# A change to a kernel

A Trainium2 kernel in Tile. Each change is traced through the code before it is run; then its result is given, and at the end why.

## The inputs

From the reference program:

~~~python
D_MODEL = 1024
BATCH = 1
SEQ = 256
DEPTH = 2
PLE_DIM = 256
D_FF = 2816
D_RNN = D_MODEL
RNN_BLOCKS = 16
RNN_BW = D_RNN // RNN_BLOCKS
CONV_W = 4
RG_C = 8.0
N_HEADS = 8
HEAD_DIM = 128
D_ATTN = N_HEADS * HEAD_DIM
Q_BLOCK = 128
N_IN = 2 * D_RNN + 3 * D_ATTN + N_HEADS + 2 * D_MODEL
EPS = 1e-6
GRID_W = 64
CTX_LEN = 256
CONV_WIDTH = 31
CONV_PAD = (CONV_WIDTH - 1) // 2
N_Q_HEADS = 16
N_KV_HEADS = 4
HEAD_DIM_2 = 64
WINDOW = 128
BLOCK = 128
ROPE_BASE = 10000.0
NORM_EPS = 1e-6
N_MOD = 9
N_CONV_LAYERS = (DEPTH + 1) // 2
N_ATTN_LAYERS = DEPTH // 2
Q_DIM = N_Q_HEADS * HEAD_DIM_2
KV_DIM = N_KV_HEADS * HEAD_DIM_2
_drawn_inputs = setup_inputs
def setup_inputs(seed=0):
    out = dict(first_inputs(seed))
    for name, value in second_inputs(seed + 1).items():
        if name != "x":
            out[name + "_2"] = value
    return out
def setup_inputs(seed=0):
    import zlib
    import numpy as np
    out = dict(_drawn_inputs(seed))
    spreads = {}
    factors = {'merge_b': 8.0,
     'rg_ba': 24.613,
     'rg_bx': 8.0,
     'q_norm': 5.802,
     'k_norm': 6.455,
     'ple_norm': 4.62,
     'ple_b_gate': 8.0,
     'conv_pw1_b_2': 8.0,
     'conv_dw_b_2': 5.441,
     'conv_ln_g_2': 2.688,
     'conv_ln_b_2': 7.131,
     'conv_pw2_b_2': 4.57,
     'attn_sink_2': 8.0}
    for name, (base, spread) in spreads.items():
        noise = np.random.default_rng([zlib.crc32(name.encode()), seed]).standard_normal(out[name].shape)
        drawn = base * np.exp(spread * noise) if base else spread * noise
        out[name] = __import__('jax').numpy.asarray(drawn.astype(out[name].dtype))
    for name, factor in factors.items():
        out[name] = (out[name] * factor).astype(out[name].dtype)
    return out
~~~

## The kernel

This version passes the check below. Parts that the changes do not touch are left out, as marked.

~~~python
import math
from contextlib import ExitStack, nullcontext
import numpy as np
import concourse.bass as bass
from concourse import mybir
from concourse._compat import with_exitstack
F32 = mybir.dt.float32
F32R = mybir.dt.float32r
BF16 = mybir.dt.bfloat16
AF = mybir.ActivationFunctionType
ALU = mybir.AluOpType
AX = mybir.AxisListType
PSUM = bass.MemoryType.PSUM
P = 128
D = 1024
KT = 8
S = 256
FF = 2816
FT = 22
EPS = 1e-6
NEG = -1.0e30
# ... lines 22 to 40 stand in the diff
NBIG = 13
ULEN = S + 2 * CPAD
_VSPEC = []
for _l in range(2):
    _VSPEC += [
        (f"ffn1_norm{_l}", 8), (f"mix_norm{_l}", 8), (f"merge_b{_l}", 16), (f"conv_w{_l}", 32),
        (f"conv_b{_l}", 8), (f"rg_ba{_l}", 8), (f"rg_bx{_l}", 8), (f"q_norm{_l}", 1),
        (f"k_norm{_l}", 1), (f"f_b{_l}", 1), (f"ffn2_norm{_l}", 8), (f"ple_norm{_l}", 8),
        (f"ple_b{_l}", 8),
    ]
_VSPEC += [("lam", 16), ("final_norm", 8), ("final_g", 8), ("c", 8), ("c_ctx", 8)]
_VSPEC += [(f"norm_g{_l}", 24) for _l in range(2)]
_VSPEC += [("pw1_b", 16), ("dw_w", 248), ("dw_b", 8), ("ln_g", 8), ("ln_b", 8), ("pw2_b", 8), ("sink", 16)]
# ... lines 54 to 60 left out
_CSPEC = [("ident", 128), ("tri", 128), ("triT", 128), ("sel", 32), ("oneh", 8), ("rot", 128), ("cos", 256), ("sin", 256)]
# ... lines 62 to 66 left out
def _constants():
# ... lines 68 to 82 left out
    inv = (10000.0 ** (-(np.arange(16, dtype=np.float32)) / np.float32(16))).astype(np.float32)
# ... lines 84 to 141 left out
        for nm, src_i, src_o in (("a", "ffn1_w_in", "ffn1_w_out"), ("b", "ffn2_w_in", "ffn2_w_out")):
            out[f"fi_{nm}{l}"] = _lay_ffin(a[src_i][l])
            out[f"fo_{nm}{l}"] = _lay_ffout(a[src_o][l])
        for nm, src_i, src_o in (("c", "ffn1_wi_2", "ffn1_wo_2"), ("d", "ffn2_wi_2", "ffn2_wo_2")):
# ... lines 146 to 155 left out
        for j, nm in enumerate(("rg_wa", "rg_wx")):
# ... lines 157 to 180 left out
def tile_body(ctx, tc, I, out, stop=None, dbg=None):
    nc = tc.nc
    V, A, G, T = nc.vector, nc.scalar, nc.gpsimd, nc.tensor
    cp = ctx.enter_context(tc.tile_pool(name="cp", bufs=1))
    wp = ctx.enter_context(tc.tile_pool(name="wp", bufs=WB))
    big = ctx.enter_context(tc.tile_pool(name="big", bufs=NBIG))
    tp = ctx.enter_context(tc.tile_pool(name="tp", bufs=2))
    sp = ctx.enter_context(tc.tile_pool(name="sp", bufs=8))
    pm = ctx.enter_context(tc.tile_pool(name="pm", bufs=4, space=PSUM))
    pst = ctx.enter_context(tc.tile_pool(name="pst", bufs=3, space=PSUM))
    pad = ctx.enter_context(tc.tile_pool(name="pad", bufs=1, space=PSUM))
    uid = [0]
    def nm(s):
        uid[0] += 1
        return f"{s}_{uid[0]}"
    X = cp.tile([P, KT, 2 * S], F32, tag="X", name="X")
    vec = cp.tile([P, NVS], F32, tag="vec", name="vec")
    ones = cp.tile([P, P], F32, tag="ones", name="ones")
    V.memset(ones, 1.0)
    nc.sync.dma_start(vec[:, 0:8], I["vec"][:, 0:8])
    raw0 = wp.tile([P, 2048], F32, tag="wraw", name="wraw0", bufs=2)
    for h in range(2):
        for k in range(4 * h, 4 * h + 4, 2):
            nc.sync.dma_start(X[:, k : k + 2, 0:S], I["x0"][:, k : k + 2, :])
        nc.sync.dma_start(raw0[:, h * 1024 : (h + 1) * 1024], I["fi_a0"][0, :, h * 1024 : (h + 1) * 1024])
    def vc(n, j=0, w=1):
# ... lines 207 to 212 stand in the diff
    tri = cp.tile([P, P], BF16, tag="trib", name="trib")
    triT = cp.tile([P, P], BF16, tag="triTb", name="triTb")
    oneh = cp.tile([40, 8], F32R, tag="onehr", name="onehr")
    def constants():
        nc.sync.dma_start(vec[:, 8:], I["vec"][:, 8:NVS])
        t = bigt([P, NC_])
        nc.sync.dma_start(t, I["cst"])
        c = lambda n: t[:, COFF[n][0] : COFF[n][0] + COFF[n][1]]
        V.tensor_copy(ident, c("ident"))
        V.tensor_copy(sel, c("sel"))
        V.tensor_copy(identb, c("ident"))
        V.tensor_copy(tri, c("tri"))
# ... lines 225 to 227 left out
    class Chunk:
        def __init__(self, src, E=2048, raw=None):
            if raw is None:
                raw = wp.tile([P, 2048], F32, tag="wraw", name=nm("wraw"), bufs=2)
                newest[0] = nc.sync.dma_start(raw[:, :E], src).ins
            self.p = []
            for o in range(0, E, 1024):
                e = min(1024, E - o)
                hi = wp.tile([P, 1024], F32R, tag="whi", name=nm("whi"))
                lo = wp.tile([P, 1024], F32R, tag="wlo", name=nm("wlo"))
                A.copy(hi[:, :e], raw[:, o : o + e])
                V.tensor_sub(lo[:, :e], raw[:, o : o + e], hi[:, :e])
                self.p.append((hi, lo))
# ... lines 241 to 244 left out
    load = Chunk
    def mm3(o, wh, wl, xh, xl, start, stop):
        T.matmul(o, wh, xh, start=start, stop=False)
        T.matmul(o, wh, xl, start=False, stop=False)
        newest[1] = T.matmul(o, wl, xh, start=False, stop=stop).ins
        return newest[1]
    def after(ins):
        return tc.issue_after(ins) if ins is not None else nullcontext()
    def ps(tag="mm"):
        pool = {"mm": pm, "st": pst, "ad": pad}[tag]
        return pool.tile([P, 512], F32, tag=tag, name=nm("ps" + tag))
    def tmp(w=S, tag=None, dt=F32, bufs=None):
        if tag is None:
            return tp.tile([P, w], dt, tag=f"t{w}", name=nm("tmp"), bufs=NT256 if w == S else NT512)
        return tp.tile([P, w], dt, tag=tag, name=nm("tmp"), bufs=bufs)
    def sm(w=2):
        return sp.tile([P, 8], F32, tag="sm", name=nm("sm"))[:, :w]
    def bigt(shape, dt=F32):
        n = 1
        for s_ in shape[1:]:
            n *= s_
        t = big.tile([P, 2048], dt, tag="big", name=nm("big"))[:, :n]
        if len(shape) == 3:
            t = t.rearrange("p (a b) -> p a b", a=shape[1])
        elif len(shape) == 4:
            t = t.rearrange("p (a b c) -> p a b c", a=shape[1], b=shape[2])
        return t
    class Sq:
        def __init__(self):
            self.n, self.last = 0, []
        def add(self, src):
            if self.n == 0:
                self.acc = tmp(S, "acc", bufs=4)
                G.tensor_tensor(out=self.acc, in0=src, in1=src, op=ALU.mult)
            elif self.n >= KT - 2:
                self.last.append(tmp())
                A.activation(self.last[-1], src, AF.Square)
            else:
                q = tmp()
                G.tensor_tensor(out=q, in0=src, in1=src, op=ALU.mult)
                G.tensor_tensor(out=self.acc, in0=self.acc, in1=q, op=ALU.add)
            self.n += 1
    def rs_cols(sq, inv, eps):
        p_ = ps("st")
        for i, q in enumerate([sq.acc] + sq.last):
# ... lines 290 to 300 stand in the diff
        for m in range(2):
            T.matmul(p_[:, m * P : (m + 1) * P], r[:, m : m + 1].to_broadcast([P, P]), ident, start=True, stop=True)
        R = tmp(S, "R")
        A.copy(R, p_[:, 0:S])
        return p_[:, 0:S], R
    def stt(o, a, s, b, op0, op1):
        V.scalar_tensor_tensor(o, a, s, b, op0, op1)
    def split(hi, lo, src):
        A.copy(hi, src)
        V.tensor_sub(lo, src, hi)
    class Pre:
        def __init__(self, gain):
            self.gain = gain
            self.h = None
        def add(self, n):
            if self.h is None:
                self.h = bigt([P, KT, S], F32R)
                self.l = bigt([P, KT, S], F32R)
                self.sq = Sq()
            x = X[:, n, 0:S]
            g = vc(self.gain, n)
            A.activation(self.h[:, n, :], x, AF.Copy, scale=g)
            stt(self.l[:, n, :], x, g, self.h[:, n, :], ALU.mult, ALU.subtract)
            self.sq.add(x)
        def done(self):
            self.r = rs_cols(self.sq, 1.0 / D, EPS)
            self.R = bcast(self.r)[1]
            self.Rb = self.R[:, None, :].to_broadcast([P, 2, S])
    def v2(ap):
        return ap.rearrange("p (a b) -> p a b", a=2)
# ... lines 331 to 336 left out
    def ffn1st(pre, fi, fo, after, hook, first=None):
# ... lines 338 to 350 left out
        for n in range(KT):
            b = ps()
            for r in range(2):
                W = load(I[fo][n, :, r * 11 * P : (r + 1) * 11 * P], 11 * P)
# ... lines 355 to 367 left out
        A.activation(t, ab, AF.Tanh, scale=1.0 / 32)
# ... lines 369 to 371 left out
        V.tensor_tensor(out=e, in0=e, in1=d, op=ALU.mult)
        for _ in range(4):
# ... lines 374 to 376 left out
        V.tensor_tensor(out=e, in0=e, in1=d, op=ALU.mult)
        atanh2(c2, e, t, d)
        V.tensor_scalar(d, lam, -1.0, 0.0, ALU.mult, ALU.max)
        V.tensor_tensor(out=c2, in0=c2, in1=d, op=ALU.add)
# ... lines 381 to 385 left out
        V.tensor_tensor(out=z, in0=w, in1=w, op=ALU.mult)
# ... lines 387 to 390 left out
    def mix(l, pre, after):
        pre.done()
        hh, hl, R, Rb, r = pre.h, pre.l, pre.R, pre.Rb, pre.r
        iv = sm()
        V.tensor_tensor(out=iv, in0=r, in1=r, op=ALU.mult)
# ... lines 396 to 405 left out
        pf = ps("st")
# ... lines 407 to 409 left out
        V.tensor_tensor(out=f1, in0=pf[:8, 0:S], in1=R[:8], op=ALU.mult)
        V.tensor_scalar(f1, f1, vec[:8, VOFF[f"f_b{l}"][0] : VOFF[f"f_b{l}"][0] + 1], None, ALU.add)
        stt(f2, f1, -1.0, f1, ALU.mult, ALU.max)
        A.activation(f2, f2, AF.Tanh, scale=0.5)
# ... lines 414 to 416 left out
        V.tensor_tensor(out=f2, in0=f2, in1=f3, op=ALU.mult)
        atanh2(f2, f2, f3, f4)
        V.tensor_scalar(f1, f1, 0.0, None, ALU.min)
        V.tensor_tensor(out=f2, in0=f2, in1=f1, op=ALU.subtract)
# ... lines 421 to 424 left out
        V.tensor_tensor(out=f3, in0=f1, in1=dc[0:8], op=ALU.subtract)
# ... lines 426 to 443 left out
            b = ps("st")
# ... lines 445 to 476 left out
        def qk(c, dst, gain):
# ... lines 478 to 490 left out
            pt = ps("st")
# ... lines 492 to 494 left out
            h0 = 2 * (c % 4)
# ... lines 496 to 515 left out
        def head(h):
            s = ps("st")
# ... lines 518 to 527 left out
            p_ = tmp(512)[:, 0 : 3 * P]
# ... lines 529 to 535 left out
            pt = ps("st")
# ... lines 537 to 556 left out
        def mgate(i, c):
# ... lines 558 to 560 left out
            for j in range(2):
                n = 2 * c + j
                A.activation(tg[i][:, n, :], t[:, j * S : (j + 1) * S], AF.Tanh, bias=hmb[:, i * 8 + n : i * 8 + n + 1], scale=0.5)
        for c in range(4):
            head(2 * c)
            mgate(0, c)
            lru_back(2 * c)
            head(2 * c + 1)
# ... lines 569 to 572 left out
        for c in range(4):
            b = gemm_pair(load(I[f"watt{l}"][c]), oh, ol)
            g = tg[1][:, 2 * c : 2 * c + 2, :].rearrange("p a b -> p (a b)")
            stt(g, g, 1.0, b, ALU.add, ALU.mult)
        mh = bigt([P, KT, S], F32R)
        ml = bigt([P, KT, S], F32R)
        for c in range(4):
            b = gemm_pair(load(I[f"wrnn{l}"][c]), yh, yl)
            g0 = tg[0][:, 2 * c : 2 * c + 2, :].rearrange("p a b -> p (a b)")
            g1 = tg[1][:, 2 * c : 2 * c + 2, :].rearrange("p a b -> p (a b)")
            stt(g0, g0, 1.0, b, ALU.add, ALU.mult)
            V.tensor_tensor(out=g0, in0=g0, in1=g1, op=ALU.add)
            split(mh[:, 2 * c : 2 * c + 2, :].rearrange("p a b -> p (a b)"), ml[:, 2 * c : 2 * c + 2, :].rearrange("p a b -> p (a b)"), g0)
        for c in range(4):
            b = gemm_pair(load(I[f"wo{l}"][c]), mh, ml)
            for j in range(2):
# ... lines 589 to 595 stand in the diff
        phl = bigt([P, 4, S], F32R)
        ph, pl = phl[:, 0:2, :], phl[:, 2:4, :]
        split(ph.rearrange("p a b -> p (a b)"), pl.rearrange("p a b -> p (a b)"), praw)
        hb = sp.tile([P, 8], F32, tag="hba", name=nm("hba"), bufs=1)
        V.tensor_scalar(hb, vc(f"ple_b{l}", 0, 8), 0.5, None, ALU.mult)
        W = load(I[f"pp{l}"])
        pj = bigt([P, KT, S])
        for c in range(4):
            q = ps()
            for j in range(2):
                for k in range(2):
                    mm3(q[:, j * S : (j + 1) * S], *W((2 * c + j) * 2 + k), ph[:, k, :], pl[:, k, :], k == 0, k == 1)
            A.copy(pj[:, 2 * c : 2 * c + 2, :].rearrange("p a b -> p (a b)"), q)
        for c in range(4):
            b = gemm_pair(load(I[f"pg{l}"][c]), pre.h, pre.l)
            t = tmp(512)
            V.tensor_tensor(out=v2(t), in0=v2(b), in1=pre.Rb, op=ALU.mult)
            for j in range(2):
                n = 2 * c + j
                tj = t[:, j * S : (j + 1) * S]
                A.activation(tj, tj, AF.Tanh, bias=hb[:, n : n + 1], scale=0.5)
                stt(tj, tj, 1.0, pj[:, n, :], ALU.add, ALU.mult)
# ... lines 618 to 624 stand in the diff
        p_ = ps("ad")
        for b in range(9):
            for h in range(2):
                raw = bigt([P, 2048])
                with after(newest[0]):
                    nc.sync.dma_start(raw, I[f"ada{l}"][9 * g + b, h])
                yield
                with after(newest[1]):
                    for q in range(4):
                        T.matmul(p_[32 * q : 32 * q + 32, :], cs[:, 4 * h + q, 16 - 2 * b : 48 - 2 * b], raw[:, q * 512 : (q + 1) * 512], start=b == 0 and h == 0, stop=b == 8 and h == 1, tile_position=(0, 32 * q))
        row = tmp(512)
        A.copy(row, p_)
        bias = tmp()[:, 0:36]
        o = VOFF[f"ada_b{l}"][0] + 36 * g
        nc.sync.dma_start(bias, I["vec"][:, o : o + 36])
        q = ps("st")
        for j in range(4):
            T.matmul(q[:, 32 * j : 32 * j + 32], row[:, j * P : (j + 1) * P], sel, start=True, stop=True)
            m = mods[:, l, 36 * g : 36 * g + 36, :].rearrange("p (b j) s -> p j b s", j=4)[:, j]
            ab = bias.rearrange("p (b j) -> p j b", j=4)[:, j, :, None].to_broadcast([P, 9, 2])
            V.tensor_tensor(out=m, in0=q[:, 32 * j : 32 * j + 18].rearrange("p (b s) -> p b s", s=2), in1=ab, op=ALU.add)
        yield
    todo = [ada(l, g) for l in range(2) for g in range(2)]
    def filler(n, keep=0):
        while n and len(todo) > keep:
            n -= 1
            if next(todo[0], 1):
                todo.pop(0)
                n += 1
    class Closing:
        def __init__(self):
            self.sq, self.gq = Sq(), Sq()
        def add(self, n):
            x = X[:, n, 0:S]
            self.sq.add(x)
            g = vc("final_norm", n)
            if n == 0:
                self.ga = tmp(S, "acc", bufs=4)
                A.activation(self.ga, x, AF.Square, scale=g)
            else:
                q = tmp()
                A.activation(q, x, AF.Square, scale=g)
                V.tensor_tensor(out=self.ga, in0=self.ga, in1=q, op=ALU.add)
        def cols(self):
            r1 = rs_cols(self.sq, 1.0 / D, EPS)
            p_ = ps("st")
# ... lines 671 to 679 left out
    def col(s):
        return slice(s * S, (s + 1) * S)
    def prepare(l):
        for i in range(3):
            sc = mods[:, l, 24 * i + 8 : 24 * i + 16, :]
            stt(sc, sc, 1.0, vc(f"norm_g{l}", 8 * i, 8)[:, :, None].to_broadcast([P, 8, 2]), ALU.add, ALU.mult)
            if i != 1:
                gt = mods[:, l, 24 * i + 16 : 24 * i + 24, :]
                V.tensor_scalar(gt, gt, 0.5, None, ALU.mult)
    def mod(l, i, what, n, s):
        j = 24 * i + 8 * what + n
        return mods[:, l, j, s : s + 1]
    class Act:
        def __init__(self, nt=KT, streams=(0, 1)):
            w = S * len(streams)
            self.o, self.per = streams[0] * S, 2048 // w
            self.hs, self.ls = [[bigt([P, self.per, w], F32R) for _ in range(-(-nt // self.per))] for _ in range(2)]
        def h(self, n, c):
            return self.hs[n // self.per][:, n % self.per, c.start - self.o : c.stop - self.o]
        def l(self, n, c):
            return self.ls[n // self.per][:, n % self.per, c.start - self.o : c.stop - self.o]
    def modnorm(l, i, s, r, H, gain=None):
        Rs = bcast(r)
        for n in range(KT):
            t = tmp()
            g = mod(l, i, 1, n, s) if gain is None else gain[:, n : n + 1]
            stt(t, X[:, n, col(s)], g, Rs[n >= RPS], ALU.mult, ALU.mult)
            A.activation(H.h(n, col(s)), t, AF.Identity, bias=mod(l, i, 0, n, s))
            stt(H.l(n, col(s)), t, mod(l, i, 0, n, s), H.h(n, col(s)), ALU.add, ALU.subtract)
    class After:
        def __init__(self):
            self.sq = [Sq(), Sq()]
        def add(self, n, s):
            self.sq[s].add(X[:, n, col(s)])
        def r(self, s):
            return rs_cols(self.sq[s], 1.0 / D, EPS)
    BOTH = slice(0, 2 * S)
    def pair_s(Ws, H, s, tag="mm"):
        bs = [ps(tag) for _ in Ws]
        js = [(i, j) for i in range(len(Ws)) for j in range(2)]
        order = [(k, q) for k in range(KT) for q in js] if len(Ws) > 1 else [(k, q) for q in js for k in range(KT)]
# ... lines 721 to 731 stand in the diff
    class Feed:
        def __init__(self, l, i, fi, fo):
            self.l, self.i, self.fi, self.fo = l, i, I[fi], I[fo]
        def ins(self, a, f0, f1, H, streams, hook=no_hook, f=None):
            both = len(streams) == 2
            f = f0 if f is None else f
            def use(f, c, g, u):
                t = tmp(512)[:, : c.stop - c.start] if both else tmp()
                A.activation(t, g, AF.Silu)
                V.tensor_tensor(out=t, in0=t, in1=u, op=ALU.mult)
                split(a.h(f - f0, c), a.l(f - f0, c), t)
            while f < f1:
                m = 2 if f == 0 and f1 > 1 else 1
                if m == 2 or not both:
                    Ws = [load(self.fi[f + q]) for q in range(m)]
                    for s in streams[::-1]:
                        for q, b in enumerate(pair_s(Ws, H, s)):
                            use(f + q, col(s), b[:, 0:S], b[:, S:512])
                else:
                    use(f, BOTH, *pair_j(load(self.fi[f]), H))
                f += m
                hook("in", f)
        def outs(self, a, f0, f1, streams, after=None, hook=no_hook, tail=None):
            both = len(streams) == 2
            nf = f1 - f0
            cuts = [(0, nf)] if nf <= 16 else [(0, 11), (11, nf)]
            n = 0
            while n < KT:
                m = 2 if n == 6 and after and both else 1
                Ws = [[load(self.fo[n + e, :, (f0 + p) * P : (f0 + q) * P], (q - p) * P) for p, q in cuts] for e in range(m)]
                for c in [BOTH] if both and m == 1 else [col(s) for s in streams[::-1]]:
                    for e in range(m):
                        b = ps()
                        for j in range(nf):
                            W, o = (Ws[e][0], 0) if j < cuts[0][1] else (Ws[e][1], cuts[1][0])
                            mm3(b[:, 0 : c.stop - c.start], *W(j - o), a.h(j, c), a.l(j, c), j == 0, j == nf - 1)
                        for s in streams[::-1]:
                            if c.start <= s * S < c.stop:
                                x = X[:, n + e, col(s)]
                                stt(x, b[:, s * S - c.start : s * S - c.start + S], mod(self.l, self.i, 2, n + e, s), x, ALU.mult, ALU.add)
                                if after:
                                    after.add(n + e, s)
                    if m == 2 and tail and c.start:
                        tail()
                n += m
                hook("out", n)
        def run(self, H, after, streams, hook=no_hook, tail=None):
            cut = (0, 11, FT) if len(streams) == 2 else (0, FT)
            for f0, f1 in zip(cut, cut[1:]):
                a = Act(f1 - f0, streams)
# ... lines 782 to 870 stand in the diff
        nc.sync.dma_start(aux[:, 0:640], I["cst"][:, COFF["rot"][0] :])
        rot, cos, sin = aux[:, 0:P], aux[:, P : P + S], aux[:, P + S : 640]
        kT = aux[:, 640:1664].rearrange("p (a b) -> p a b", a=2)
        half = (slice(0, 64), slice(64, P))
        vt = bigt([P, 4, 256])
        Wv, Wk = load(I["av"][0]), load(I["ak"][0])
        def keys_values(h):
            b = ps()
            for m in range(2):
                tb = slice((2 * h + m) * P, (2 * h + m + 1) * P)
                for k in range(KT):
                    mm3(b[:, m * S : (m + 1) * S], H.h(k, tb), H.l(k, tb), *Wv(k, S), k == 0, k == KT - 1)
            A.copy(vt[:, 2 * h : 2 * h + 2, :].rearrange("p a b -> p (a b)"), b)
            return pair_s([Wk], H, h)[0]
        b = keys_values(1)
        for t in range(2):
            A.copy(kT[:, t, P : 3 * P], b[:, t * S : (t + 1) * S])
        def rope(dst, src, scale):
            t, u = tmp(512), tmp(512)
            A.activation(t, src, AF.Copy, scale=scale)
            pr = ps("st")
            T.matmul(pr, rot, t, start=True, stop=True)
            G.tensor_tensor(out=v2(t), in0=v2(t), in1=cos[:, None, :].to_broadcast([P, 2, S]), op=ALU.mult)
            V.tensor_tensor(out=v2(u), in0=v2(pr), in1=sin[:, None, :].to_broadcast([P, 2, S]), op=ALU.mult)
# ... lines 895 to 944 left out
                pt = ps("st")
# ... lines 946 to 967 left out
        for h in range(N):
# ... lines 969 to 971 left out
            if h % 2 == 0:
                pp = bigt([P, 2, 2, 512])
            turn(pr, pp[:, h % 2])
            if h + 2 < N:
                next(g[h + 2])
# ... lines 977 to 979 left out
        for c in range(4):
            b = pair_s([load(I["ao"][c])], o, 0)[0]
            for j in range(2):
                n = 2 * c + j
                x = X[:, n, xs]
                stt(x, b[:, j * S : (j + 1) * S], mod(l, 1, 2, n, 0), x, ALU.mult, ALU.add)
                after.add(n, 0)
    def dump(s=0):
        for n in range(KT):
            nc.sync.dma_start(out[:, n, :], X[:, n, col(s)])
    warm = pst.tile([P, 512], F32, tag="st", name="warm")
    A.activation(sm(1), ones[:, 0:1], AF.Silu)
    for _ in range(WARM):
        T.matmul(warm[:, 0:P], ones, ones, start=True, stop=True)
    pre = Pre("ffn1_norm0")
    for n in range(KT):
        pre.add(n)
    first = Chunk(None, raw=raw0)
    constants()
    V.memset(cs, 0.0)
    for j, n in enumerate(("c", "c_ctx")):
        A.activation(cs[:, :, 16 + j], vc(n, 0, 8), AF.Silu)
    c2, m2 = softplus_table()
    class Background:
        def __init__(self):
            self.q, self.credit = [], 0.0
        def run(self, us):
            self.credit += us
            while self.q and self.credit > 0:
                c = next(self.q[0], None)
                if c is None:
                    self.q.pop(0)
                else:
# ... lines 1013 to 1025 stand in the diff
            c = After()
# ... lines 1027 to 1046 stand in the diff
        mix(l, p1, p2)
# ... lines 1048 to 1054 stand in the diff
        if l == 0:
# ... lines 1056 to 1076 stand in the diff
    modnorm(0, 0, 0, r12, H, gain=gg)
    R = bcast(r1)[1]
    for n in range(KT):
        x = X[:, n, col(0)]
# ... lines 1081 to 1148 stand in the diff
        return dump()
    H = Act(KT, (0,))
    modnorm(1, 2, 0, nxt.r(0), H)
    nxt = After()
    Feed(1, 2, "fi_d1", "fo_d1").run(H, nxt, (0,))
    R = bcast(nxt.r(0))[0]
    for n in range(KT):
        x = X[:, n, col(0)]
        stt(x, x, vc("final_g", n), R, ALU.mult, ALU.mult)
        if n % 2:
            nc.sync.dma_start(out[:, n - 1 : n + 1, :], X[:, n - 1 : n + 1, col(0)])
_OUT = (P, KT, S)
def kernel(**inputs):
    import concourse.bacc as _bacc
# ... lines 1163 to 1169 stand in the diff
        tile_body(tc, I, out)
    r = _run(nc, [arrays], core_ids=[0])
    o = r.results[0]["out"]
    return np.ascontiguousarray(o.transpose(2, 1, 0).reshape(1, S, D))
~~~

## The check

Each version is built for the chip and then run in the instruction-level simulator with its race detector on. The run must end, and the outputs must be finite and agree with the reference within bounds. A version can fail by a data race, a semaphore race, a deadlock, NaN or inf, wrong values, a read of memory that it has not written, or a refusal by the build. The simulator fills memory that was never written with NaN and refuses most reads of bytes that still belong to an earlier tile. Tile gives a tile its slot at its first write; tiles of one tag take their slots in the order in which the code first writes them, while other ready work may be reordered; a deadlock over slots is found when the kernel is built.

## Change 1, to the kernel above

~~~diff
--- before.py
+++ after.py
@@ -22,19 +22,10 @@
 RG_C = 8.0
 CONVW = 31
 CPAD = 15
-NPE = 12
-BG_IN = 2.2
-BG_OUT = 2.6
-BG_PLE = 3.0
-BG_X = 18.0
-ADA_X = 0
-ADA_J = 4
 WARM = 14
-BG_0 = 8.0
 RPS = 2
-ADA_F = 3
-AHEAD = 8
-LATE = (7, 8)
+TAPS_PE = {5: 15, 6: 31, 7: 31}
+CONV_ORDER = "h0 h1 a h6 a h2 a p6 a h3 a h7 h4 a h5 p7 p5"
 NT256 = 6
 NT512 = 4
 WB = 5
@@ -207,6 +198,8 @@
         return vec[:, VOFF[n][0] + j : VOFF[n][0] + j + w]
     mhalf = cp.tile([P, 8], F32, tag="mhalf", name="mhalf")
     V.memset(mhalf, -0.5)
+    onesd = cp.tile([P, P], F32, tag="onesd", name="onesd")
+    V.memset(onesd, 1.0 / D)
     ident = cp.tile([P, P], F32, tag="ident", name="ident")
     sel = cp.tile([P, 32], F32, tag="sel", name="sel")
     identb = cp.tile([P, P], BF16, tag="identb", name="identb")
@@ -290,11 +283,11 @@
             for m in range(2):
                 T.matmul(p_[:, m : m + 1], q[:, m * P : (m + 1) * P], ones[:, 0:1], start=i == 0 and m == 0, stop=i == 2 and m == 1)
         return rs_psum(p_, inv, eps)
-    def rs_psum(p_, inv, eps):
-        v = sm()
-        V.tensor_scalar(v, p_[:, 0:2], inv, eps, ALU.mult, ALU.add)
-        r = sm()
-        G.tensor_tensor(out=r, in0=v, in1=mhalf[:, 0:2], op=ALU.pow)
+    def rs_psum(p_, inv, eps, w=2):
+        v = sm(w)
+        V.tensor_scalar(v, p_[:, 0:w], inv, eps, ALU.mult, ALU.add)
+        r = sm(w)
+        G.tensor_tensor(out=r, in0=v, in1=mhalf[:, 0:w], op=ALU.pow)
         return r
     def bcast(r):
         p_ = ps("st")
@@ -589,7 +582,7 @@
                 x = X[:, 2 * c + j, 0:S]
                 stt(x, b[:, j * S : (j + 1) * S], 0.5, x, ALU.mult, ALU.add)
                 after.add(2 * c + j)
-    def ple(l, pre, after, hook):
+    def ple(l, pre, after):
         pre.done()
         praw = tmp(512)
         nc.sync.dma_start(praw, I[f"pT{l}"])
@@ -618,7 +611,6 @@
                 x = X[:, n, 0:S]
                 stt(x, tj, 0.5, x, ALU.mult, ALU.add)
                 after.add(n)
-            hook("ple", c)
     mods = cp.tile([P, 2, 72, 2], F32, tag="mods", name="mods")
     cs = cp.tile([P, KT, 48], F32, tag="cs", name="cs")
     def ada(l, g):
@@ -721,11 +713,11 @@
         for k, (i, j) in order:
             mm3(bs[i][:, j * S : (j + 1) * S], *Ws[i](j * KT + k), H.h(k, col(s)), H.l(k, col(s)), k == 0 and j == 0, k == KT - 1 and j == 1)
         return bs
-    def pair_j(W, H):
+    def pair_j(W, H, by_k=False):
         bs = [ps(), ps()]
-        for j, b in enumerate(bs):
-            for k in range(KT):
-                mm3(b, *W(j * KT + k), H.h(k, BOTH), H.l(k, BOTH), k == 0, k == KT - 1)
+        order = [(j, k) for j in range(2) for k in range(KT)]
+        for j, k in sorted(order, key=lambda q: q[1]) if by_k else order:
+            mm3(bs[j], *W(j * KT + k), H.h(k, BOTH), H.l(k, BOTH), k == 0, k == KT - 1)
         return bs
     def no_hook(*_):
         pass
@@ -782,89 +774,102 @@
                 self.ins(a, f0, f1, H, streams, hook)
                 self.outs(a, f0, f1, streams, after if f1 == FT else None, hook, tail)
     class Conformer:
-        def __init__(self, l, s, npe):
-            self.l, self.s, self.npe = l, s, npe
-            self.C = bigt([P, KT, S])
-        def front(self, H):
-            s, npe = self.s, self.npe
-            self.acc = tmp(S, "acc", bufs=4)
-            U = {}
-            Uhl = bigt([P, 3, 2, ULEN], F32R) if npe else None
-            self.marks = marks = {}
-            def head(n):
-                with after(marks.get(n - 2)):
-                    b = pair_s([load(I["pw1"][n])], H, s)[0]
-                t = tmp()
-                A.activation(t, b[:, S:512], AF.Sigmoid, bias=vc("pw1_b", 8 + n))
-                u = U[n] = tp.tile([P, ULEN], F32, tag="U", name=nm("U"), bufs=2)
-                G.memset(u[:, 0:CPAD], 0.0)
-                G.memset(u[:, CPAD + S : ULEN], 0.0)
-                stt(u[:, CPAD : CPAD + S], b[:, 0:S], vc("pw1_b", n), t, ALU.add, ALU.mult)
-                if not npe:
-                    return
-                Us = Uhl[:, n % 3]
+        def __init__(self, l):
+            self.l = l
+            self.Cs = [bigt([P, 4, 2 * S]) for _ in range(2)]
+            self.U, self.Us = {}, {}
+        def C(self, n):
+            return self.Cs[n // 4][:, n % 4, :]
+        def pointwise(self, n, H):
+            b = pair_j(load(I["pw1"][n]), H)
+            t = tmp(512)
+            A.activation(t, b[1], AF.Sigmoid, bias=vc("pw1_b", 8 + n))
+            u = self.U[n] = tp.tile([P, 2, ULEN], F32, tag="U", name=nm("U"), bufs=3)
+            G.memset(u[:, :, 0:CPAD], 0.0)
+            G.memset(u[:, :, CPAD + S : ULEN], 0.0)
+            stt(u[:, :, CPAD : CPAD + S], v2(b[0]), vc("pw1_b", n), v2(t), ALU.add, ALU.mult)
+            if n in TAPS_PE:
+                Us = self.Us[n] = bigt([P, 2, 2, ULEN], F32R)
                 split(Us[:, 0], Us[:, 1], u)
-                whl = sp.tile([P, 2, npe], F32, tag="whl", name=nm("whl"), bufs=2)
-                dw = vc("dw_w", n * CONVW, npe)
-                A.copy(whl[:, 0].bitcast(F32R), dw)
-                V.tensor_tensor(out=whl[:, 1], in0=dw, in1=whl[:, 0], op=ALU.subtract)
-                pc = ps("st")
-                for j in range(npe):
-                    dg = tp.tile([P, 2, P], F32R, tag="t256", name=nm("dg"), bufs=NT256)
-                    A.activation(dg[:, 0, :], ident, AF.Copy, scale=whl[:, 0, j : j + 1])
-                    G.tensor_scalar(dg[:, 1, :], ident, whl[:, 1, j : j + 1], None, ALU.mult)
-                    marks[n] = mm3(pc[:, 0:S], dg[:, 0, :], dg[:, 1, :], Us[:, 0, j : j + S], Us[:, 1, j : j + S], j == 0, j == npe - 1)
-                A.activation(self.C[:, n, :], pc[:, 0:S], AF.Identity, bias=vc("dw_b", n))
-            head(0)
-            yield 2.8
+        def taps_pe(self, n):
+            npe, Us = TAPS_PE[n], self.Us.pop(n)
+            whl = sp.tile([P, 2, CONVW], F32, tag="whl", name=nm("whl"), bufs=2)[:, :, :npe]
+            dw = vc("dw_w", n * CONVW, npe)
+            A.copy(whl[:, 0].bitcast(F32R), dw)
+            V.tensor_tensor(out=whl[:, 1], in0=dw, in1=whl[:, 0], op=ALU.subtract)
+            pc = ps("st")
+            for j in range(npe):
+                dg = tp.tile([P, 2, P], F32R, tag="t256", name=nm("dg"), bufs=NT256)
+                A.activation(dg[:, 0, :], ident, AF.Copy, scale=whl[:, 0, j : j + 1])
+                G.tensor_scalar(dg[:, 1, :], ident, whl[:, 1, j : j + 1], None, ALU.mult)
+                mm3(v2(pc), dg[:, 0, :], dg[:, 1, :], Us[:, 0, :, j : j + S], Us[:, 1, :, j : j + S], j == 0, j == npe - 1)
+                yield
+            A.activation(self.C(n), pc, AF.Identity, bias=vc("dw_b", n))
+        def taps(self):
             for n in range(KT):
-                if n + 1 < KT:
-                    head(n + 1)
-                    yield 2.8
-                c, u = self.C[:, n, :], U.pop(n)
+                npe = TAPS_PE.get(n, 0)
+                c, u = v2(self.C(n)), self.U.pop(n)
                 w = lambda j: vc("dw_w", n * CONVW + j)
                 if not npe:
-                    V.tensor_scalar(c, u[:, 0:S], w(0), vc("dw_b", n), ALU.mult, ALU.add)
+                    V.tensor_scalar(c, u[:, :, 0:S], w(0), vc("dw_b", n), ALU.mult, ALU.add)
                 for j in range(npe or 1, CONVW):
-                    stt(c, u[:, j : j + S], w(j), c, ALU.mult, ALU.add)
-                    yield 0.4
-                if n == 0:
-                    G.tensor_copy(self.acc, c)
-                elif n < KT - 1:
-                    G.tensor_tensor(out=self.acc, in0=self.acc, in1=c, op=ALU.add)
+                    stt(c, u[:, :, j : j + S], w(j), c, ALU.mult, ALU.add)
+                    yield 0.75
+        def front(self, H):
+            back = Background()
+            back.q.append(self.taps())
+            for w in CONV_ORDER.split():
+                if w[0] == "h":
+                    self.pointwise(int(w[1]), H)
+                    back.run(7.5 if int(w[1]) else 0.0)
+                elif w[0] == "p":
+                    for _ in self.taps_pe(int(w[1])):
+                        back.run(0.68)
+                else:
+                    filler(3)
+                    back.run(3.6)
+            back.run(1e9)
         def norm(self):
-            s, C = self.s, self.C
+            C = self.C
             p_ = ps("st")
-            T.matmul(p_[:, 0:S], ones, self.acc, start=True, stop=False)
-            self.marks[KT] = T.matmul(p_[:, 0:S], ones, C[:, KT - 1, :], start=False, stop=True).ins
-            mu = tmp()
-            A.activation(mu, p_[:, 0:S], AF.Copy, scale=1.0 / D)
+            for n in range(KT):
+                self.mark = T.matmul(p_, onesd, C(n), start=n == 0, stop=n == KT - 1).ins
             pv = ps("st")
             for n in range(KT):
-                c = C[:, n, :]
-                V.tensor_tensor(out=c, in0=c, in1=mu, op=ALU.subtract)
-                q = tmp()
-                A.activation(q, c, AF.Square)
-                for m in range(2):
-                    T.matmul(pv[:, m : m + 1], q[:, m * P : (m + 1) * P], ones[:, 0:1], start=n == 0 and m == 0, stop=n == KT - 1 and m == 1)
-            R = bcast(rs_psum(pv, 1.0 / D, EPS))[1]
-            self.Z = Act(KT, (s,))
+                V.tensor_tensor(out=C(n), in0=C(n), in1=p_, op=ALU.subtract)
+                q = tmp(512)
+                A.activation(q, C(n), AF.Square)
+                for m in range(4):
+                    T.matmul(pv[:, m : m + 1], q[:, m * P : (m + 1) * P], ones[:, 0:1], start=n == 0 and m == 0, stop=n == KT - 1 and m == 3)
+            r = rs_psum(pv, 1.0 / D, EPS, 4)
+            R = ps("st")
+            for m in range(4):
+                T.matmul(R[:, m * P : (m + 1) * P], r[:, m : m + 1].to_broadcast([P, P]), ident, start=True, stop=True)
+            self.Z = Act()
             for n in range(KT):
-                c = C[:, n, :]
+                c = C(n)
                 stt(c, c, vc("ln_g", n), R, ALU.mult, ALU.mult)
                 A.activation(c, c, AF.Silu, bias=vc("ln_b", n))
-                split(self.Z.h(n, col(s)), self.Z.l(n, col(s)), c)
-        def back(self, after, parts=((0, 1), (2,), (3,))):
-            l, s = self.l, self.s
-            for cs_ in parts:
-                for c, b in zip(cs_, pair_s([load(I["pw2"][c]) for c in cs_], self.Z, s)):
-                    for j in range(2):
-                        n = 2 * c + j
-                        t = tmp()
-                        A.activation(t, b[:, j * S : (j + 1) * S], AF.Identity, scale=mod(l, 1, 2, n, s), bias=bg2[:, n, s : s + 1])
-                        x = X[:, n, col(s)]
-                        V.tensor_tensor(out=x, in0=x, in1=t, op=ALU.add)
-                        after.add(n, s)
+                split(self.Z.h(n, BOTH), self.Z.l(n, BOTH), c)
+        def back(self, after, tail):
+            l = self.l
+            def use(n, s, b):
+                t = tmp()
+                A.activation(t, b, AF.Identity, scale=mod(l, 1, 2, n, s), bias=bg2[:, n, s : s + 1])
+                x = X[:, n, col(s)]
+                V.tensor_tensor(out=x, in0=x, in1=t, op=ALU.add)
+                after.add(n, s)
+            for c in range(3):
+                for j, b in enumerate(pair_j(load(I["pw2"][c]), self.Z, c == 0)):
+                    for s in (1, 0):
+                        use(2 * c + j, s, b[:, s * S : (s + 1) * S])
+            W = load(I["pw2"][3])
+            for s in (1, 0):
+                b = pair_s([W], self.Z, s)[0]
+                for j in range(2):
+                    use(6 + j, s, b[:, j * S : (j + 1) * S])
+                if s:
+                    tail()
     def attend(l, H, after):
         xs = col(0)
         aux = big.tile([P, 2048], F32, tag="big", name=nm("big"))
@@ -1013,13 +1018,10 @@
                     self.credit -= c
             if not self.q:
                 self.credit = 0.0
-    back = Background()
-    SLACK = {"in": BG_IN, "out": BG_OUT, "ple": BG_PLE}
     def hook_ada(kind, i):
         if i % 3 < 2 if kind == "in" else i % 2:
             filler(1, keep=2)
-    def hook_b0(kind, i):
-        hook_ada(kind, i)
+    def hook_b1(kind, i):
         if (kind, i) == ("in", 3):
             nc.sync.dma_start(X[:, :, S : 2 * S], I["ctx0"])
         if (kind, i) == ("in", 7):
@@ -1027,20 +1029,11 @@
             for n in range(KT):
                 c.add(n, 1)
             V.tensor_copy(rctx, c.r(1))
-    def hook_bg(kind, i):
-        back.run(SLACK[kind])
-    def hook_x(kind, i):
-        back.run(SLACK[kind])
-        if kind == "out" and i > KT - ADA_X:
-            filler(1)
-    def ctx_norm(cv):
-        cv.norm()
-        yield 10.0
     rctx = sp.tile([P, 2], F32, tag="rctx", name="rctx", bufs=1)
     bg2 = cp.tile([P, 8, 2], F32, tag="bg2", name="bg2")
     for l in range(2):
         p1 = Pre(f"mix_norm{l}")
-        ffn1st(pre, f"fi_a{l}", f"fo_a{l}", p1, hook_bg if l else hook_ada, None if l else first)
+        ffn1st(pre, f"fi_a{l}", f"fo_a{l}", p1, no_hook if l else hook_ada, None if l else first)
         if stop == f"ffn1_{l}":
             return dump()
         p2 = Pre(f"ffn2_norm{l}")
@@ -1048,7 +1041,7 @@
         if stop == f"mix_{l}":
             return dump()
         p3 = Pre(f"ple_norm{l}")
-        ffn1st(p2, f"fi_b{l}", f"fo_b{l}", p3, hook_bg if l else hook_b0)
+        ffn1st(p2, f"fi_b{l}", f"fo_b{l}", p3, hook_b1 if l else hook_ada)
         if stop == f"ffn2_{l}":
             return dump()
         pre = Closing() if l else Pre("ffn1_norm1")
@@ -1056,21 +1049,12 @@
             filler(99, keep=2)
             prepare(0)
             V.tensor_tensor(out=bg2, in0=mods[:, 0, 40:48, :], in1=vc("pw2_b", 0, 8)[:, :, None].to_broadcast([P, 8, 2]), op=ALU.mult)
-            H = Act(KT, (1,))
+        else:
+            H = Act()
             modnorm(0, 0, 1, rctx, H)
-        ple(l, p3, pre, hook_bg)
+        ple(l, p3, pre)
         if stop == f"ple_{l}":
             return dump()
-        if l == 0:
-            cur = After()
-            Feed(0, 0, "fi_c0", "fo_c0").run(H, cur, (1,))
-            if stop == "b2ffn1c_0":
-                return dump(1)
-            H = Act(KT, (1,))
-            modnorm(0, 1, 1, cur.r(1), H)
-            cc_ = Conformer(0, 1, 0)
-            back.q += [cc_.front(H), ctx_norm(cc_)]
-    H = Act(KT, (0,))
     r1, r12 = pre.cols()
     gg = sp.tile([P, 8], F32, tag="gg", name="gg", bufs=1)
     V.tensor_tensor(out=gg, in0=vc("final_norm", 0, 8), in1=mods[:, 0, 8:16, 0], op=ALU.mult)
@@ -1081,68 +1065,46 @@
         stt(x, x, vc("final_norm", n), R, ALU.mult, ALU.mult)
     if stop == "first":
         return dump()
-    back.run(1e9)
+    H2 = []
+    def tail_of(l, i, cur):
+        def tail():
+            H2.append(Act())
+            modnorm(l, i, 1, cur.r(1), H2[-1])
+        return tail
+    def then(l, i, cur):
+        H = H2.pop()
+        modnorm(l, i, 0, cur.r(0), H)
+        return H
+    cur = After()
+    Feed(0, 0, "fi_c0", "fo_c0").run(H, cur, (0, 1), tail=tail_of(0, 1, cur))
+    if stop in ("b2ffn1_0", "b2ffn1c_0"):
+        return dump("c" in stop)
+    H = then(0, 1, cur)
+    cv = Conformer(0)
+    cv.front(H)
+    cv.norm()
+    with after(cv.mark):
+        filler(12)
     nxt = After()
-    cc_.back(nxt, ((0, 1),))
-    cur = After()
-    Feed(0, 0, "fi_c0", "fo_c0").run(H, cur, (0,), hook_x)
-    if stop == "b2ffn1_0":
-        return dump()
-    H = Act(KT, (0,))
-    modnorm(0, 1, 0, cur.r(0), H)
-    cx = Conformer(0, 0, NPE)
-    back.q.append(cx.front(H))
-    back.run(BG_0)
-    cc_.back(nxt, ((2,), (3,)))
-    Hc = Act(KT, (1,))
-    V.tensor_copy(rctx, nxt.r(1))
-    modnorm(0, 2, 1, rctx, Hc)
-    ff = Feed(0, 2, "fi_d0", "fo_d0")
-    a = Act(AHEAD)
-    left = 38 - ADA_J - ADA_X
-    for f in range(AHEAD):
-        late = f - (AHEAD - len(LATE))
-        if late < 0:
-            for _ in range(ADA_F):
-                if left > 0:
-                    filler(1)
-                    left -= 1
-                back.run(BG_X / ADA_F)
-        elif late == 0:
-            back.run(1e9)
-            cx.norm()
-        with after(cx.marks[LATE[late]] if late >= 0 else None):
-            ff.ins(a, 0, f + 1, Hc, (1,), f=f)
-    filler(left)
-    cx.back(nxt)
+    cv.back(nxt, tail_of(0, 2, nxt))
     if stop in ("b2mid_0", "b2midc_0"):
         return dump("c" in stop)
-    H = Act()
-    modnorm(0, 2, 0, nxt.r(0), H)
-    modnorm(0, 2, 1, rctx, H)
-    nxt = After()
-    ff.ins(a, 0, AHEAD, H, (0,))
-    hook = lambda *_: filler(1)
-    ff.outs(a, 0, AHEAD, (0, 1), None, hook)
-    a = Act(FT - AHEAD)
-    ff.ins(a, AHEAD, FT, H, (0, 1), hook)
-    filler(99)
-    prepare(1)
-    H = Act()
-    ff.outs(a, AHEAD, FT, (0, 1), nxt, hook, lambda: modnorm(1, 0, 1, nxt.r(1), H))
+    H = then(0, 2, nxt)
+    cur = After()
+    prep = []
+    def hook_j(kind, i):
+        filler(1)
+        if not todo and not prep:
+            prep.append(prepare(1))
+    Feed(0, 2, "fi_d0", "fo_d0").run(H, cur, (0, 1), hook_j, tail_of(1, 0, cur))
     if stop in ("b2ffn2_0", "b2ffn2c_0"):
         return dump("c" in stop)
-    modnorm(1, 0, 0, nxt.r(0), H)
+    H = then(1, 0, cur)
     cur = After()
-    H2 = []
-    def tail():
-        H2.append(Act())
-        modnorm(1, 1, 1, cur.r(1), H2[0])
-    Feed(1, 0, "fi_c1", "fo_c1").run(H, cur, (0, 1), tail=tail)
+    Feed(1, 0, "fi_c1", "fo_c1").run(H, cur, (0, 1), tail=tail_of(1, 1, cur))
     if stop in ("b2ffn1_1", "b2ffn1c_1"):
         return dump("c" in stop)
-    H = H2[0]
-    modnorm(1, 1, 0, cur.r(0), H)
+    H = then(1, 1, cur)
     nxt = After()
     attend(1, H, nxt)
     if stop == "b2mid_1":
@@ -1163,7 +1125,7 @@
     import concourse.tile as _tile
     from concourse.bass_utils import run_bass_kernel_spmd as _run
     arrays = layout(inputs)
-    nc = _bacc.Bacc("TRN2", target_bir_lowering=False, num_devices=1)
+    nc = _bacc.Bacc("TRN2", target_bir_lowering=False, num_devices=1, dynamic_dma_scratch_size=1024)
     I = {n: nc.dram_tensor(n, a.shape, mybir.dt.from_np(a.dtype), kind="ExternalInput").ap() for n, a in arrays.items()}
     out = nc.dram_tensor("out", _OUT, F32, kind="ExternalOutput").ap()
     with _tile.TileContext(nc, schedule_with_timeline_sim=True) as tc:
~~~

### Trace

1. The hunks in order.
 - Constants: `NPE`, the `BG_*`, `ADA_*`, `AHEAD` and `LATE` go. `TAPS_PE` and `CONV_ORDER` come in.
 - `onesd`: a [128,128] F32 tile in `cp`, 512 bytes per partition.
 - `rs_psum` takes a width `w`.
 - `ple` loses its hook argument and its hook call.
 - `pair_j` gains `by_k`.
 - `Conformer` is rewritten for both streams: two `big` tiles `Cs`, tag `U` with 3 buffers of [P,2,286], `Us` in `big`, taps driven by `Background` credit, and four-column statistics.
 - Hooks: `hook_b1` replaces `hook_b0`, and runs in layer 1.
 - Main sequence: `H = Act()` before the second `ple`, then joint feeds with tails.
 - `dynamic_dma_scratch_size=1024` in the `Bacc` call.

2. Removed names. Do callers of `NPE`, `AHEAD`, `hook_bg` or `ctx_norm` survive in printed lines? `ffn1st` now gets `no_hook`, `hook_ada` or `hook_b1`, and `ple(l, p3, pre)` matches the new signature. `Background` is defined further down than `Conformer`, but `front` is called only after both exist. No printed caller is left over.

3. `onesd` and `rs_psum`. `V.memset(onesd, 1.0 / D)` writes the tile long before `T.matmul(p_, onesd, C(n), ...)`. With `w=4`, `mhalf[:, 0:w]` lies inside [P,8] and `sm(4)` inside its 8 columns. `pv[:, 0:4]` is written by the four matmuls of each `n`. The single start at `n == 0 and m == 0` clears the bank's bits, so the first write to each other column overwrites and later ones add, which is the has_written rule of the Trainium skill's PSUM page. This closes.

4. `pair_j` with `by_k`. Two accumulation groups are interleaved, `bs[0]` and `bs[1]`. They are separate PSUM tiles of 512 F32, one bank each, so neither start flag touches the other. `k == 0` still comes first in each group after the stable sort. Closed.

5. The context half. `X[:, :, S:2*S]` is loaded at ("in", 3) and `rctx` is written at ("in", 7) through `hook_b1`, in layer 1's second feed. `modnorm(0, 0, 1, rctx, H)` follows under `else:`, also layer 1. `prepare(0)` ran in layer 0 after `filler(99, keep=2)`. Writers precede readers, though the call of the hook inside `ffn1st` is among the omitted lines.

6. `big` slots, 13 of them. `Act()` has w=512 and per=4, so 2+2=4 slots. In layer 1's `ple`: 4 for H, 2 for `p3`, 1 for `phl`, 1 for `pj`, giving 8. In a joint feed: H 4, `a` 6, up to 2 `raw` tiles, giving 12. At the tail H is past its last read, so `a` 6 + new H 4 + raw 2 = 12. In `front`: H 4, `Cs` 2, at most 3 `Us`, raw 2, giving 11. No slot waits on a later first write in these counts.

7. Tag `U`, 3 slots, first writes in the order 0, 1, 6, 2, 3, 7, 4, 5. `u6` and `u7` have all 31 taps on the tensor engine, so their last reader is `split(Us[:, 0], Us[:, 1], u)`. Does `u5` find a slot while `u3` and `u4` are live? `u7` is free after its split, and slots come from a free pool. So `u5` takes that slot and this closes.

8. Operands of the new forms. `V.tensor_tensor(out=C(n), in0=C(n), in1=p_, ...)` and `stt(c, c, vc("ln_g", n), R, ...)` each have one PSUM tensor. `G.memset` and `G.tensor_scalar` touch SBUF only. `pc` is one bank, and `v2(pc)` matches the [P,2,256] moving view `Us[:, 0, :, j : j + S]`; the largest index is 30+256=286, the row length. Legal.

9. Credit schedule in `front`. The PE columns need `C(n)` to be written by `A.activation(self.C(n), pc, AF.Identity, ...)` at the end of `taps_pe(n)`, before `taps` runs `stt(c, u[:, :, j : j + S], w(j), c, ...)` for the same n. For n=5, `npe` is 15, so `for j in range(npe or 1, CONVW)` starts at j=15 with no initial `tensor_scalar`. Does the credit hold `taps` back until `p5` ends? `Background.run` adds `us` and takes steps while credit is positive. Each step costs 0.75, so the steps taken are the total credit over 0.75, rounded up.
 - h0 gives 0.
 - h1: 7.5, 10 steps, n=0 at 10.
 - a: 3.6, 5 steps, n=0 at 15.
 - h6: 25. a: 30, so n=0 is done.
 - h2: n=1 at 10. a: n=1 at 15.
 - p6: 31 × 0.68 = 21.08, 28 steps. n=1 finishes and n=2 is at 13.
 - a: 18. h3: 28. a: n=2 finishes and n=3 is at 3.
 - h7: 13. h4: 23. a: 4 steps, 27.
 - h5: 10 steps. n=3 finishes and n=4 is at 7.

10. Check by totals before p7: seven paid h's give 52.5, six a's give 21.6, p6 gives 21.08. The sum is 95.18, or 127 steps, which is 4×30+7. This agrees with step 9.

11. During p7 another 21.08 is spent. Channels 0 to 4 end at 150 steps, which cost 112.5. At the 26th iteration of p7 the total is 95.18 + 17.68 = 112.86, above 112.5, so step 151 runs. That step is n=5: `self.U.pop(5)` succeeds because h5 has run, and the `stt` at j=15 reads `C(5)`. `p5` has not started. After p7 the total is 116.26, i.e. 156 steps, six of them in n=5.

12. Who wrote `C(5)` before that? `C(5)` is `self.Cs[1][:, 1, :]`. Printed writers of `Cs[1]` up to then are `C(6)` at the end of p6 and `C(4)` from its taps, which are columns 2 and 0. Column 1 has no writer. The `big` slot has held earlier tiles, so the bytes still belong to one of them. Scheduling cannot rescue this: the `stt` is traced ahead of the activation, so dependency tracking makes the later activation wait on it as a write after read.

13. p5 itself: 15 × 0.68 = 10.2 brings the total to 126.46, 169 steps. All 16 taps of n=5 would be spent before the activation, which would then overwrite them with the first 15 taps alone. So even with harmless stale bytes, channel block 5 would lose taps 15 to 30. Channels 6 and 7 have empty tap loops, so they are unaffected.

14. Space. `U` grows from 2×1144 to 3×2288 bytes, about 4.5 KiB, plus 512 for `onesd`, while the scratch argument falls to 1024. The full total needs omitted tiles and cannot be formed.

15. Weighing. The premature read of `C(5)` follows from fixed trace-time arithmetic and occurs on every schedule. Wrong values for block 5 would come later from the same cause. The forecast is that the simulator refuses the read of never-written bytes in `Cs[1]` that belong to an earlier tile.

Verdict before the run: it reads memory that it has not written, or goes out of bounds (chance of passing: 4 in 100).

### Result

The version read memory that it had not written, or went out of bounds.

~~~text
RuntimeError: Attempt to read data for sbuf tensor big_2718_19299 (id: 2352) accessed memory that's potentially conflicting with
  - big_2740_19456 (line 259, id: 2369)
~~~

## Trying a fix

Step 11 found it, and step 12 its owner. `big_2718` is `Cs[1]`, whose first write comes with `C(6)`. `big_2740`, 22 names later, is the third `raw` of the first `a`, whose bytes remain in column 1. `p5` must precede step 151; swapping it with `p7` does that.

~~~diff
--- before.py
+++ after.py
@@ -26,5 +26,5 @@
 RPS = 2
 TAPS_PE = {5: 15, 6: 31, 7: 31}
-CONV_ORDER = "h0 h1 a h6 a h2 a p6 a h3 a h7 h4 a h5 p7 p5"
+CONV_ORDER = "h0 h1 a h6 a h2 a p6 a h3 a h7 h4 a h5 p5 p7"
 NT256 = 6
 NT512 = 4
~~~

Credit before `p5` stays 95.18; its 10.2 brings 105.38, or 141 steps, short of the 150 that finish channel 4. `C(5)` is therefore written before its tap at j=15 is traced. `p7` then reaches 126.46, enough for all 166 steps, and `u6` and `u7` exist when popped. The order of first writes of `U` and `Us` stays the same; only `Us` 7 lives longer. A later fault hidden by the early stop is the main risk. Chance of passing: 86 in 100.

The patched version passed the check.

The run confirms that tracing `p5` before `p7` removes the refused read; the patched version was not run on a chip. The patch cures the fault and gives up no part of the change. It leaves a margin of nine steps, 141 against 150, and `taps` still checks nothing, so a guard there would be another place to mend. The 22-name count behind the third `raw` assumes that the left-out lines 241 to 244 of `Chunk` create no name.

## Why change 1 failed

The deciding rule, stated in the section on the check and shown in the message, is that most reads of bytes still belonging to another tile are refused. Tap work is traced by credit, and nothing in `taps` checks that its column of `C` exists.

In the original kernel, where `npe` is not 0, `head(n)`, called before the taps of n, wrote its column of `C` first; where `npe` is 0, the `V.tensor_scalar` that opens the taps wrote it.

By the code a chip would be harmed too: the later activation overwrites block 5, losing taps 15 to 30 (not run).

The trace in hindsight. The forecast was right. Steps 11 and 12 decided it, and both recount correctly. Step 13 is false in "169 steps": credit 126.46 would allow that many, but the generator has only 150 + 16 = 166, costing 124.5. Its conclusion holds, as all 16 taps are still spent before the activation. The second fault it names, block 5 overwritten, is absent from the patched version. Step 5 leans on omitted lines of `ffn1st`, and step 14 leaves the space total open; the build reached the simulator, so space did not stop it.

To carry over. When producers and consumers are interleaved at trace time by a credit count, run the credit sum to the first consumer step of each item and check that its producer has already been traced.
